# A change to a kernel

A Trainium2 kernel in raw Bass. Each change is traced through the code before it is run; then its result is given, and at the end why.

## The inputs

From the reference program:

~~~python
D_MODEL = 1024
BATCH = 1
SEQ = 256
DEPTH = 1
CONV_WIDTH = 512
CONV_KERNEL = 31
N_HEADS = 8
QK_NOPE_DIM = 64
QK_ROPE_DIM = 32
V_HEAD_DIM = 64
Q_LORA_RANK = 384
KV_LORA_RANK = 256
ROPE_THETA = 10000.0
Q_BLOCK = 128
QK_HEAD_DIM = QK_NOPE_DIM + QK_ROPE_DIM
MLA_WIDTH = N_HEADS * V_HEAD_DIM
D_FF = 2816
FFN_KERNEL = 3
N_BRANCHES = 2
NORM_EPS = 1e-6
IN_SPLITS = (2 * CONV_WIDTH, Q_LORA_RANK, KV_LORA_RANK, QK_ROPE_DIM, N_BRANCHES * D_MODEL)
D_IN = 2 * CONV_WIDTH + Q_LORA_RANK + KV_LORA_RANK + QK_ROPE_DIM + N_BRANCHES * D_MODEL
DEPTH_2 = 2
CHUNK = 64
RMS_EPS = 1e-6
POOL_WINDOWS = (2, 4, 8, 16)
N_POOL_GROUPS = len(POOL_WINDOWS)
POOL_WIDTH = D_MODEL // 2
POOL_GROUP = POOL_WIDTH // N_POOL_GROUPS
CONV_CH = D_MODEL // 2
CONV_K = 3
MIX_IN0 = POOL_WIDTH + 3 * CONV_CH
HEAD_DIM = 64
N_Q_HEADS = D_MODEL // HEAD_DIM
N_KV_HEADS = 2
Q_PER_KV = N_Q_HEADS // N_KV_HEADS
WINDOW = 128
WINDOW_CHUNKS = -(-WINDOW // CHUNK)
N_BUCKETS = 32
MAX_DISTANCE = 128
def setup_inputs(seed=0):
    out = dict(first_inputs(seed))
    for name, value in second_inputs(seed + 1).items():
        if name != "x":
            out[name + "_2"] = value
    return out
def setup_inputs(seed=0):
    import zlib
    import numpy as np
    out = dict(_drawn_inputs(seed))
    spreads = {}
    factors = {'conv_ln_b': 2.702,
     'q_norm_g': 8.0,
     'kv_norm_g': 3.246,
     'ev_norm_ffn_2': 3.09,
     'od_norm_mix_2': 3.952,
     'od_sinks_2': 64.0,
     'od_b_o_2': 10.242,
     'od_norm_ffn_2': 2.67,
     'final_norm_2': 23.222,
     'od_b_qkv_2': 3.76}
    for name, (base, spread) in spreads.items():
        noise = np.random.default_rng([zlib.crc32(name.encode()), seed]).standard_normal(out[name].shape)
        drawn = base * np.exp(spread * noise) if base else spread * noise
        out[name] = __import__('jax').numpy.asarray(drawn.astype(out[name].dtype))
    for name, factor in factors.items():
        out[name] = (out[name] * factor).astype(out[name].dtype)
    return out
~~~

## The kernel

This version passes the check below. Parts that the changes do not touch are left out, as marked.

~~~python
import concourse.bass as bass
from concourse import mybir
from contextlib import ExitStack
import numpy as np
P = 128
T = 256
D = 1024
KD = D // P
CW = 512
TAPS = 31
PADC = TAPS // 2
QR, KVR = 384, 256
# ... lines 13 to 22 left out
NS = 3
# ... lines 24 to 48 left out
def spread(first, count, before=0, after=0):
    return [-1] * before + list(range(first, first + count)) + [-1] * after
# ... lines 51 to 142 left out
PLAN = make_plan()
# ... lines 144 to 151 left out
def pieces():
    out = []
    for n, tiles in enumerate(PLAN.jobs):
        gs = sorted({g for g, _, _ in tiles})
# ... lines 156 to 159 left out
    for i, (n, mine, _, _) in enumerate(out):
# ... lines 161 to 175 left out
RELEASE = release_points()
# ... lines 177 to 181 left out
def moe_release(j):
# ... lines 183 to 185 left out
    return False, sum(not (k != "D" and h == 1) for k, _, h in MOE[:j + 1])
# ... lines 187 to 198 left out
CONSTS = [("ident", P), ("before", P), ("first_row", 2 * NE), ("jless", 64), ("inv_freq", 1), ("sign", 1),
          ("token", 4)]
CC = {}
# ... lines 202 to 215 left out
def program(nc, wall, x_d, params_d, consts_d, pos_d, onehot_d, relb_d, poolw_d, recip_d, fgain_d,
# ... lines 217 to 221 left out
    with ctx:
        top = [(nc.sbuf_base + 63) // 64 * 64]
        def place(name, shape, dt, at=None):
            size = (int(np.prod(shape[1:])) * 4 + 63) // 64 * 64
# ... lines 226 to 229 left out
            return nc.alloc_sbuf_tensor_at(name, shape, dt, offset=off)
        def sem(name):
            return ctx.enter_context(nc.semaphore(name))
# ... lines 233 to 251 left out
        ones = place("ones", [P, P], f32)
# ... lines 253 to 292 left out
        poolw = place("poolw", [P, 4, P], f32, 20 * KB)
        onehot = place("onehot", [32, 384], f32, 12 * KB + 256)
        relb = place("relb", [32, NH2], f32, 13 * KB + 768)
        ttab = place("ttab", [NH2, 384], f32, 14 * KB)
        pre = place("pre", [P, 2, T], f32, 0)
        z = place("z", [P, 4, T + 2], f32, 2 * KB)
        zc = place("zc", [P, 4, T], f32, 6 * KB + 128)
        PP = 16 + T
        pu = place("pu", [P, 4, PP], f32, 40 * KB)
        pa = place("pa", [P, PP], f32, 44 * KB + 512)
        pb_ = place("pb", [P, PP], f32, 45 * KB + 768)
        pooled = place("pooled", [P, 4, T], f32, 47 * KB)
        yb = place("yb", [P, 2, T], f32, 51 * KB)
        KX = 384
        oh2 = place("oh2", [P, KD, T], f32r, 0)
        ol2 = place("ol2", [P, KD, T], f32r, 8 * KB)
        btab = place("btab", [P, NH2, KX], f32, 24 * KB)
        q2 = place("q2", [P, KD, T], f32, 48 * KB)
        k2 = place("k2", [P, 4, T], f32, 56 * KB)
        v2 = place("v2", [P, 2, 512], f32, 60 * KB)
        kk = place("kk", [P, 3, T], f32, 64 * KB)
        s2 = place("s2", [P, 2, 2, KX], f32, 64 * KB)
        p2T = place("p2T", [P, 2, 2, KX], f32, 16 * KB)
        zeros = place("zeros", [P, D], f32, 20 * KB)
        xgh = place("xgh", [P, KD, P], f32r, 64)
        xgl = place("xgl", [P, KD, P], f32r, 4 * KB + 64)
        ath = place("ath", [P, 2, 4, P], f32r, 8 * KB + 64)
        atl = place("atl", [P, 2, 4, P], f32r, 12 * KB + 64)
        htm = place("htm", [P, 2, D], f32, 16 * KB + 64)
        xtm = place("xtm", [P, 2, D], f32, 24 * KB + 128)
        mgain = place("mgain", [P, D + P], f32, 64 * KB + 128)
        hrow = place("hrow", [P, 2, DW], f32, 56 * KB)
        fgain = place("fgain", [P, D], f32, 36 * KB)
        sg = place("sg", [P, 2, 512], f32, 40 * KB)
        act_ = place("act_", [P, 512], f32, 44 * KB)
        lg = place("lg", [P, 2, NE], f32, 46 * KB)
        rank = place("rank", [P, 2, NE], f32, 46 * KB + 64)
        ex = place("ex", [P, 2, NE], f32, 46 * KB + 128)
        rs = place("rs", [P, 16], f32, 46 * KB + 192)
        selm = place("selm", [P, 2, NE], f32, 46 * KB + 256)
        comb = place("comb", [P, 2, NE], f32, 46 * KB + 320)
        row = place("row", [P, 2, NE], f32, 46 * KB + 384)
        spill = place("spill", [P, 2, NE], f32, 46 * KB + 448)
        rr = place("rr", [P, 2, 2], f32, 46 * KB + 512)
        rsum = place("rsum", [P, 2], f32, 46 * KB + 576)
        idx = place("idx", [P, 4], i32, 46 * KB + 640)
        wrow = place("wrow", [P, 4], f32, 46 * KB + 704)
        cnt = place("cnt", [P, NE], f32, 46 * KB + 768)
        tabled = place("tabled", [P, 1], f32, 46 * KB + 832)
        table_ahead = place("table_ahead", [P, 1], f32, 46 * KB + 896)
        sel0 = place("sel0", [P, 2, P], f32, 32 * KB + 256)
        last = place("last", [P, 2, P], f32r, 33 * KB + 256)
        slot = place("slot", [P, 2], f32, 34 * KB + 256)
        cmp1 = place("cmp1", [P, 2, NE, NE], f32, 47 * KB)
        cmp2 = place("cmp2", [P, 2, NE, NE], f32, 47 * KB + 512)
        xgt = place("xgt", [P, D], f32, 48 * KB)
        ysb = place("ysb", [P, D], f32, 52 * KB)
        yrow1 = place("yrow1", [P, 2, D], f32, 56 * KB)
        yrow2 = place("yrow2", [P, 2, D], f32, 16 * KB + 64)
        outb = place("outb", [P, 2, D], f32, 0)
        ylh = place("ylh", [P, D], f32r, 48 * KB)
        yll = place("yll", [P, D], f32r, 8 * KB)
        junk = place("junk", [P, D], f32, 40 * KB)
        psum = ctx.enter_context(nc.psum_tensor("psum", [P, 8, 512], f32))
        bank = [psum[:, i, :] for i in range(8)]
        ident = con[:, CC["ident"]:CC["ident"] + P]
        before = con[:, CC["before"]:CC["before"] + P]
        first_row = con[:, CC["first_row"]:CC["first_row"] + 2 * NE]
        rows0 = mgain[:, D:D + P]
        def pcol(name, i):
            return par[:, COL[name] + i:COL[name] + i + 1]
        w_loaded = [sem(f"w_loaded{i}") for i in range(NW)]
        hi_done, lo_done = sem("hi_done"), sem("lo_done")
        jobs_done = sem("jobs_done")
# ... lines 367 to 373 stand in the diff
        var_done, std_done = sem("var_done"), sem("std_done")
        summed, pool_step = sem("summed"), sem("pool_step")
        sq2_done, summed2 = sem("sq2_done"), sem("summed2")
        var2_done, rsq_done, rstd_sqrt = sem("var2_done"), sem("rsq_done"), sem("rstd_sqrt")
        norm_done, values_turned = sem("norm_done"), sem("values_turned")
        table_loaded, f_side, f_pool = sem("table_loaded"), sem("f_side"), sem("f_pool")
        h_hi, h_lo = sem("h_hi"), sem("h_lo")
        xg1_done, values_zeroed = sem("xg1_done"), sem("values_zeroed")
        lat_normed = sem("lat_normed")
        ln_silu, ln_hi, ln_lo = sem("ln_silu"), sem("ln_hi"), sem("ln_lo")
        o_hi, o_lo = sem("o_hi"), sem("o_lo")
        m_sum, m_hi, m_lo = sem("m_sum"), sem("m_hi"), sem("m_lo")
        f_hi, f_lo = sem("f_hi"), sem("f_lo")
        f_act, f_prod, f_tap, f_acc = sem("f_act"), sem("f_prod"), sem("f_tap"), sem("f_acc")
        vstep, astep = sem("vstep"), sem("astep")
        gate_sig, glu_done, gates_sig = sem("gate_sig"), sem("glu_done"), sem("gates_sig")
        conv_step, xc_done, xn_done = sem("conv_step"), sem("xc_done"), sem("xn_done")
        ang_ready, rope_sin, rope_ready = sem("ang_ready"), sem("rope_sin"), sem("rope_ready")
        ang_step = sem("ang_step")
        s_done, neg_done, exp_done, prob_done = sem("s_done"), sem("neg_done"), sem("exp_done"), sem("prob_done")
        max_done = sem("max_done")
        keys_zeroed, key_biased, query_biased = sem("keys_zeroed"), sem("key_biased"), sem("query_biased")
        value_biased = sem("value_biased")
        tr_done, pt_done, pv_done = sem("tr_done"), sem("pt_done"), sem("pv_done")
        x_new, biased, pads_set = sem("x_new"), sem("biased"), sem("pads_set")
        pre_done, z_done, u_copied = sem("pre_done"), sem("z_done"), sem("u_copied")
        pooled_done, pool_mm, yb_done = sem("pooled_done"), sem("pool_mm"), sem("yb_done")
        y_hi, y_lo, p_hi, p_lo = sem("y_hi"), sem("y_lo"), sem("p_hi"), sem("p_lo")
        edges_set, window_step = sem("edges_set"), sem("window_step")
        table_mm, table_out, table_rep, bias_ready = sem("table_mm"), sem("table_out"), sem("table_rep"), sem("bias_ready")
        bias_rest = sem("bias_rest")
        xtm_mm, xtm_out, xtm_sq = sem("xtm_mm"), sem("xtm_out"), sem("xtm_sq")
        tok_var, tok_std, h_rows = sem("tok_var"), sem("tok_std"), sem("h_rows")
        h_first, rows_scaled = sem("h_first"), sem("rows_scaled")
        logit_mm, routed_max, routed_exp = sem("logit_mm"), sem("routed_max"), sem("routed_exp")
        rank_done, slot_mm, flag_ready, idx_ready = sem("rank_done"), sem("slot_mm"), sem("flag_ready"), sem("idx_ready")
        sel_ready = sem("sel_ready")
        zeros_set, rows_zeroed, dispatched = sem("zeros_set"), sem("rows_zeroed"), sem("dispatched")
        xg_loaded, xgt_mm, xg_hi, xg_lo = sem("xg_loaded"), sem("xgt_mm"), sem("xg_hi"), sem("xg_lo")
        gu_done, parts_used = sem("gu_done"), sem("parts_used")
        silu_done, prod_done = sem("silu_done"), sem("prod_done")
        t_done, at_hi, at_lo = sem("t_done"), sem("at_hi"), sem("at_lo")
        y_out, y_stored, rows_ready = sem("y_out"), sem("y_stored"), sem("rows_ready")
        slot_loaded, last_ready = sem("slot_loaded"), sem("last_ready")
        picked, row_added, last_hi, last_lo = sem("picked"), sem("row_added"), sem("last_hi"), sem("last_lo")
        row_back = [sem(f"row_back{i}") for i in range(4)]
        gains_loaded, added = sem("gains_loaded"), sem("added")
        fin_sq, fin_var, fin_std = sem("fin_sq"), sem("fin_var"), sem("fin_std")
        fin_rstd, fin_out, stored = sem("fin_rstd"), sem("fin_out"), sem("stored")
        block = ctx.enter_context(nc.Block())
        def wait_job(eng, n):
            eng.wait_ge(jobs_done, n + 1)
        def wait_drained(eng, n):
            if n in TAKEN:
                eng.wait_ge(x_new, TAKEN[n])
            else:
                eng.wait_ge(drained[n % 4], ON_BANK[n])
        def jb(n):
            return bank[n % 4][:, 0:T]
        def wait_release(eng, g):
            kind, count = RELEASE[g]
            eng.wait_ge(jobs_done if kind == "job" else granules_used, count)
        @block.sync
        def _(sp):
            sp.dma_start(xres[:], x_d).then_inc(x_loaded, 16)
            sp.dma_start(wraw[:, 0, 0:GW // 2], wall[0, :, 0:GW // 2]).then_inc(first_loaded, 16)
            sp.dma_start(wraw[:, 0, GW // 2:GW], wall[0, :, GW // 2:GW]).then_inc(w_loaded[0], 16)
            sp.dma_start(wraw[:, 1, :], wall[1, :, :]).then_inc(w_loaded[1], 16)
            sp.dma_start(par[:, KD:NPARAM], params_d[:, KD:NPARAM]).then_inc(par_loaded, 16)
            sp.dma_start(con[:], consts_d).then_inc(con_loaded, 16)
            sp.dma_start(posi[:], pos_d).then_inc(con_loaded, 16)
            for g in range(2, GD + 2):
                if g >= NW:
                    if g - NW in WHOLE:
                        wait_release(sp, g - NW)
                    else:
                        sp.wait_ge(lo_done, TURN[g - NW] + 1)
                sp.dma_start(wraw[:, g % NW, :], wall[g, :, :]).then_inc(w_loaded[g % NW], 16)
            def load_expert(E, back, last=False):
                for j in range(2, BODY + 2):
                    g = GD + j
                    if j == 12:
                        sp.wait_ge(y_out, E * 2 + 2)
                        sp.dma_start(rows_out[bass.ds(E * P, P), :], ysb[:]).then_inc(y_stored, 16)
                    if last and j == 20:
                        sp.dma_start(slot[:], rows_in[NE * P:(NE + 1) * P, D:DW]).then_inc(slot_loaded, 16)
                        sp.wait_ge(y_stored, NE * 16 + 16)
                        sp.sem_inc(rows_ready, 1)
                    if j == 30:
                        sp.wait_ge(dispatched, 64)
                        sp.wait_ge(xgt_mm, E * 2 + 2)
                        sp.dma_start(xgt[:], rows_in[bass.ds(E * P + 2 * P, P), 0:D]).then_inc(xg_loaded, 16)
                    sp.wait_ge(lo_done, E * BODY + (GS + j - NW + 1))
                    sp.dma_start(wraw[:, g % NW, :],
                                 wall[bass.ds(E * BODY + (g - back * BODY), 1), :, :].rearrange("g p n -> (g p) n")
                                 ).then_inc(w_loaded[g % NW], 16)
            with sp.Fori(0, NE - 1) as E:
                load_expert(E, 0)
            sp.wait_ge(flag_ready, 1)
            over = sp.value_load(flag[0:1, 0:1])
            with sp.If(over > 0):
                load_expert(NE - 1, 0)
                with sp.Fori(NE, 2 * NE) as E:
                    load_expert(E, NE)
                sp.dma_start(slot[:], rows_in[2 * NE * P:(2 * NE + 1) * P, D:DW]).then_inc(slot_loaded, 16)
                sp.wait_ge(y_stored, 2 * NE * 16 + 16)
                sp.sem_inc(rows_ready, 1)
            with sp.Else():
                load_expert(NE - 1, 0, True)
            for t in range(2):
                sp.wait_ge(fin_out, t + 1)
                sp.dma_start(out_d[t * P:(t + 1) * P, :], outb[:, t, :]).then_inc(stored, 16)
            sp.wait_ge(stored, 32)
# ... lines 487 to 492 stand in the diff
            def sum_squares(first):
                for c in range(1, KD):
                    pool.wait_ge(sq_done, first + c + 1)
                    if c == 1:
                        if steps[0]:
                            pool.wait_ge(stat_done, STAT_OF[first])
                        add(ssum[:], sq[:, 0, :], sq[:, 1, :], pool_step)
                    else:
                        pool.wait_ge(pool_step, steps[0])
                        add(ssum[:], ssum[:], sq[:, c, :], summed if c == KD - 1 else pool_step)
                    steps[0] += c < KD - 1
            sum_squares(SQ["x"])
            turned_by = [0]
            def angle(ins):
                ins.then_inc(ang_step, 1)
                turned_by[0] += 1
                pool.wait_ge(ang_step, turned_by[0])
            po = nc.gpsimd
            a0, a1, a2 = ang[:, 0, :], ang[:, 1, :], ang[:, 2, :]
            pool.wait_ge(con_loaded, 32)
            angle(po.tensor_copy(a0, posi[:]))
            angle(po.tensor_scalar(a0, a0, con[:, CC["inv_freq"]:CC["inv_freq"] + 1], None, MUL))
            MAGIC = 12582912.0
            angle(po.tensor_scalar(a1, a0, float(1 / (2 * np.pi)), MAGIC, MUL, ADD))
            angle(po.tensor_scalar(a1, a1, MAGIC, None, SUB))
            two_pi = 2 * np.pi
            c1 = 6.28125
            c2 = float(np.float32(round((two_pi - c1) * 2 ** 22) / 2 ** 22))
            c3 = float(np.float32(two_pi - c1 - c2))
            for part in (c1, c2, c3):
                angle(po.tensor_scalar(a2, a1, -part, None, MUL))
                angle(po.tensor_tensor(a0, a2, a0, ADD))
            PI = 3.1415925
            angle(po.tensor_scalar(a1, a0, PI, -PI, ALU.min, MAX))
            po.tensor_scalar(a2, a1, 0.0, None, MAX)
            angle(po.tensor_scalar(a0, a1, 0.0, None, ALU.min))
            angle(po.tensor_tensor(a2, a2, a0, SUB))
            po.tensor_scalar(a2, a2, -1.0, float(np.pi / 2), MUL, ADD).then_inc(ang_ready, 1)
            pool.wait_ge(rope_sin, 2)
            pool.memset(tq[0:64, :], 1.0)
            angle(po.tensor_copy(cosb[:], ropet[:, 1, :]))
            angle(po.tensor_scalar(sinb[:], ropet[:, 0, :], con[:, CC["sign"]:CC["sign"] + 1], None, MUL))
            po.tensor_copy(tq[64:96, :], cosb[64:96, :])
            po.tensor_copy(tq[96:128, :], sinb[96:128, :]).then_inc(rope_ready, 1)
            pool.wait_ge(rope_ready, 1)
            pool.wait_ge(stat_done, 3)
            pool.memset(vpad1[:], 0.0).then_inc(values_zeroed, 1)
            pool.wait_ge(m_sum, KD)
            pool.dma_start(onehot[:], onehot_d).then_inc(table_loaded, 16)
            pool.dma_start(relb[:], relb_d).then_inc(table_loaded, 16)
            sum_squares(SQ["h2"])
            pool.memset(zeros[:], 0.0).then_inc(zeros_set, 1)
            pool.wait_ge(zeros_set, 1)
            pool.dma_start(rows_in[P:, D:DW].rearrange("(b p) d -> p b d", p=P),
                           zeros[:, 0:DW - D].rearrange("p (a d) -> p a d", a=1).broadcast_to([P, 2 * NE + 1, DW - D])
                           ).then_inc(rows_zeroed, 16)
            pool.dma_start(rows_in[P:, 0:D].rearrange("(b p) d -> p b d", p=P),
                           zeros[:].rearrange("p (a d) -> p a d", a=1).broadcast_to([P, 2 * NE + 1, D])
                           ).then_inc(rows_zeroed, 16)
            pool.dma_start(rows_out[NE * P:, :].rearrange("(b p) d -> p b d", p=P),
                           zeros[:].rearrange("p (a d) -> p a d", a=1).broadcast_to([P, NE + 1, D])
                           ).then_inc(rows_zeroed, 16)
            for i in range(2 * NF):
                pool.wait_ge(f_side, i + 1)
                add(facc[:, i // 2 % 2, i % 2, :], facc[:, i // 2 % 2, i % 2, :], fside[:, i // 2 % 2, i % 2, :], f_pool)
            pool.wait_ge(f_pool, 2 * NF)
            pool.wait_ge(rows_zeroed, 48)
            pool.dma_start(recip[:], recip_d).then_inc(late, 16)
            pool.dma_start(poolw[:], poolw_d).then_inc(late, 16)
            pool.wait_ge(table_out, 1)
            pool.dma_start(scratch.rearrange("q h r -> h q r"),
                           ttab[:].rearrange("h (a r) -> h a r", a=1).broadcast_to([NH2, P, 384])
                           ).then_inc(table_rep, 16)
            for c in range(KD):
# ... lines 567 to 609 left out
            for first_head in (0, NH2 // 2):
                for part, first, cols, src in ((low, 0, slice(128, 320), 127), (high, 64, slice(192, KX), 127 + 64),
                                               (low, 0, slice(0, 64), 255), (high, 64, slice(0, 128), 255)):
                    width = cols.stop - cols.start
                    pool.dma_start(btab[part, first_head:first_head + NH2 // 2, cols],
                                   bass.AP(scratch.tensor, first * skew + src + first_head * 384,
# ... lines 616 to 645 left out
        def _(pe):
# ... lines 647 to 662 left out
                    once(lo_done, TURN[g] + 1)
                    if ready is not None:
                        once(*ready(k))
                    s = TURN[g] % NS
                    first_k, last_k = k == PLAN.jobs[n][0][2], k == PLAN.jobs[n][last][2]
                    if moving is None:
                        mm = three(jb(n), whi[:, s, off:off + P], wlo[:, s, off:off + P], xh[:, k, :], xl[:, k, :],
                                   first_k, last_k)
                    else:
                        t = slice(moving * P, moving * P + P)
                        mm = three(bank[n % 4][:, :], xh[:, k, t], xl[:, k, t], whi[:, s, off:off + 512],
                                   wlo[:, s, off:off + 512], first_k, last_k)
                if ends_job:
                    mm.then_inc(jobs_done, 1)
                elif ends_granule:
                    mm.then_inc(granules_used, 1)
            at_piece = [0]
            def job(n, xh, xl, ready=None, moving=None):
                while at_piece[0] < len(PIECES) and PIECES[at_piece[0]][0] == n:
                    piece(at_piece[0], xh, xl, ready, moving)
                    at_piece[0] += 1
            def whole_job(n, x, ready):
                if n >= 4:
                    wait_drained(pe, n - 4)
                for g, off, k in PLAN.jobs[n]:
                    once(first_loaded, 16)
                    if n:
                        once(w_loaded[g % NW], 16 * (g // NW + 1))
                    once(*ready(k))
                    mm = nc.tensor.matmul(jb(n), wraw[:, g % NW, off:off + P], x[:, k, :], start=(k == 0),
                                          stop=(k == PLAN.jobs[n][-1][2]))
                mm.then_inc(jobs_done, 1)
                at_piece[0] += 1
            def whole_values(t):
                n = AT["v1"] + t
                wait_drained(pe, n - 4)
                for g, off, k in PLAN.jobs[n]:
                    once(w_loaded[g % NW], 16 * (g // NW + 1))
                    once(lat_normed, 3 + k + 1)
                    mm = nc.tensor.matmul(bank[n % 4][:, :], lat[:, 3 + k, t * P:(t + 1) * P],
                                          wraw[:, g % NW, off:off + 512], start=(k == 0), stop=(k == 1))
                mm.then_inc(jobs_done, 1)
                at_piece[0] += 1
            def job_pair(n, xh, xl, ready):
                for last in (False, True):
                    for m in (n, n + 1):
                        if not last:
                            wait_drained(pe, m - 4)
                        for g, off, k in PLAN.jobs[m][KD - 1:] if last else PLAN.jobs[m][:KD - 1]:
                            once(lo_done, TURN[g] + 1)
                            once(*ready(k))
                            s = TURN[g] % NS
                            mm = three(jb(m), whi[:, s, off:off + P], wlo[:, s, off:off + P], xh[:, k, :], xl[:, k, :],
                                       k == 0, k == KD - 1)
                        if last:
                            mm.then_inc(jobs_done, 1)
                at_piece[0] += 2
            def sums(chunks, ready, b=7):
                if stat[0] and b == 7:
                    pe.wait_ge(stat_read, stat[0])
                for c, chunk in enumerate(chunks):
                    pe.wait_ge(*ready(c))
                    mm = nc.tensor.matmul(bank[b][:, 0:T], ones[:], chunk, start=(c == 0), stop=(c == len(chunks) - 1))
                mm.then_inc(stat_done, 1)
                stat[0] += 1
            def squares(n, first):
                sums([sq[:, c, :] for c in range(n)], lambda c: (sq_done, first + c + 1))
            def rehearsed(count):
                pe.wait_ge(stat_read, stat[0])
                pe.wait_ge(summed, count)
                nc.tensor.matmul(bank[7][:, 0:T], ones[:], ssum[:], start=True, stop=True)
            def summed_squares(count):
                sums([ssum[:]], lambda c: (summed, count))
            pe.wait_ge(ones_set, 1)
# ... lines 737 to 742 stand in the diff
            whole_job(3, xg1, lambda k: (xg1_done, k + 1))
            for n in range(4, AT["latent"] + 5):
                job(n, ah, al, first)
            pe.wait_ge(con_loaded, 32)
            for n in range(5, 7):
                job(AT["latent"] + n, ah, al)
            squares(3, SQ["q"])
            job(GJ[0], ah, al)
            squares_kv = [sq[:, 3 + c, :] for c in range(2)]
            sums(squares_kv, lambda c: (sq_done, SQ["kv"] + c + 1), 6)
            for j in range(1, 5):
                job(GJ[j], ah, al)
            for t in range(2):
                whole_values(t)
            def project(h):
                whole_job(HJ[h], lat, lambda k: (lat_normed, k + 1))
                whole_job(HJ[h] + 1, lat[:, 3:5, :], lambda k: (lat_normed, 3 + k + 1))
            def scores(h):
                wait_drained(pe, HJ[h] + 1)
                if h >= 2:
                    pe.wait_ge(exp_done, 2 * h - 2)
                for t in range(2):
                    mm = nc.tensor.matmul(bank[4 + 3 * (h % 2)][:, t * T:(t + 1) * T], qhd[:, h % 3, t * P:(t + 1) * P],
                                          khd[:, h % 3, :], start=True, stop=True)
                mm.then_inc(s_done, 1)
            def flip(h):
                pe.wait_ge(prob_done, 2 * h + 2)
                if h:
                    pe.wait_ge(pt_done, h)
                for kt in range(2):
                    for t in range(2):
                        mm = nc.tensor.transpose(bank[5][:, kt * T + t * P:kt * T + (t + 1) * P],
                                                 prob[:, h % 2, t, kt * P:(kt + 1) * P], ident)
                mm.then_inc(tr_done, 1)
            def weigh(p):
                pe.wait_ge(pt_done, 2 * p + 2)
                if p:
                    pe.wait_ge(o_lo, p)
                for a in range(2):
                    for kt in range(2):
                        mm = nc.tensor.matmul(bank[6][:, 0:T], vpad1[:, kt, (2 * p + a) * P:(2 * p + a + 1) * P],
                                              probT[:, a, kt, :], start=(a == 0 and kt == 0), stop=(a == 1 and kt == 1))
                mm.then_inc(pv_done, 1)
            def gate(j):
                whole_job(GJ[j], xg1, lambda k: (xg1_done, k + 1))
            for h in range(0, 3):
                project(h)
            scores(0); gate(5); scores(1); gate(6); flip(0); scores(2)
            project(3); project(4); flip(1); scores(3)
            project(5); weigh(0); gate(7); flip(2); scores(4)
            gate(8); flip(3); scores(5)
            project(6); weigh(1); project(7); flip(4); scores(6)
            gate(9); flip(5); scores(7)
            gate(10); weigh(2); flip(6); gate(11); flip(7); gate(12); weigh(3)
            sums([acc[:, c, :] for c in range(4)], lambda c: (conv_step, 4 * TAPS))
            gate(13)
            squares(4, SQ["ln"])
            gate(14)
            gate(15)
            for i in range(KD):
                job(AT["mla_out"] + i, oh, ol, lambda k: (o_lo, k + 1))
            for i in range(KD):
                job(AT["conv_out"] + i, lnh, lnl, lambda k: (ln_lo, k + 1))
            for i in range(KD):
                job(AT["w_out"] + i, mh, ml, lambda k: (m_lo, k + 1))
            job_pair(AT["up1"], ah, al, lambda k: (h_lo, KD + k + 1))
            rehearsed(2)
            summed_squares(2)
            for i in range(2, 2 * NF):
                job(AT["up1"] + i, ah, al)
            pe.wait_ge(table_loaded, 32)
            nc.tensor.matmul(bank[6][0:NH2, 0:384], relb[:, :], onehot[:, :], start=True, stop=True)
            nc.tensor.matmul(bank[6][0:NH2, 0:384], relb[:, :], onehot[:, :], start=True, stop=True).then_inc(table_mm, 1)
            for i in range(KD):
# ... lines 817 to 820 left out
            nc.tensor.matmul(bank[7][:, 0:T], ones[:], ssum[:], start=True, stop=True)
            pe.wait_ge(summed2, KD)
            nc.tensor.matmul(bank[7][:, T:2 * T], ones[:], rlat[:], start=True, stop=True).then_inc(stat_done, 1)
# ... lines 824 to 842 left out
            def mix_part(n, ks):
                if ks[0] == mixed[0]:
                    wait_drained(pe, n - 4)
                for k in ks:
                    g, off, _ = PLAN.jobs[n][k]
# ... lines 848 to 877 left out
            def turn_values():
                pe.wait_ge(value_biased, 1)
                for t in range(2):
                    mm = nc.tensor.transpose(bank[7][:, t * P:(t + 1) * P], kk[:, 2, t * P:(t + 1) * P], ident)
# ... lines 882 to 892 left out
            def flip2(p, a):
                pe.wait_ge(prob_done, 2 * NH1 + p + 1)
                pe.wait_ge(pt_done, NH1 + 2 * p + a)
                for b in range(3):
                    mm = nc.tensor.transpose(bank[6][:, b * P:(b + 1) * P], s2[:, p % 2, a, b * P:(b + 1) * P], ident)
# ... lines 898 to 901 left out
                vs = [v2[:, kt, (2 * (p // 4) + a) * P:(2 * (p // 4) + a + 1) * P] for a in range(2) for kt in range(2)]
                pt = p2T[:, p % 2, :, :]
                for a in range(2):
                    nc.tensor.matmul(bank[7][:, 0:P], vs[2 * a], pt[:, a, 0:P], start=(a == 0), stop=(a == 1))
                for a in range(2):
                    nc.tensor.matmul(bank[7][:, P:T], vs[2 * a], pt[:, a, P:T], start=(a == 0), stop=False)
                    mm = nc.tensor.matmul(bank[7][:, P:T], vs[2 * a + 1], pt[:, a, T:KX], start=False, stop=(a == 1))
                mm.then_inc(pv_done, 1)
            def output(i, k0, k1):
                n = AT["w_o"] + i
                if k0 == 0:
                    wait_drained(pe, n - 4)
                for g, off, k in PLAN.jobs[n][k0:k1]:
                    once(lo_done, TURN[g] + 1)
                    once(o_lo, 4 + k + 1)
                    s = TURN[g] % NS
                    mm = three(jb(n), whi[:, s, off:off + P], wlo[:, s, off:off + P], oh2[:, k, :], ol2[:, k, :],
                               k == 0, k == KD - 1)
                if k1 == KD:
                    mm.then_inc(jobs_done, 1)
                    at_piece[0] += 1
            for p in range(2):
                job(AT["q2"] + p, ah, al)
            turn_values()
            scores2(0)
            job(AT["q2"] + 2, ah, al)
            scores2(1)
            job(AT["q2"] + 3, ah, al)
            for p in range(4):
                if p:
                    scores2(p + 1)
                flip2(p, 0)
                if p:
                    weigh2(p - 1)
                flip2(p, 1)
                job(AT["q2"] + p + 4, ah, al)
            scores2(5)
            flip2(4, 0)
            weigh2(3)
            flip2(4, 1)
            output(0, 0, 3); output(1, 0, 3)
            scores2(6)
            weigh2(4)
            flip2(5, 0)
            output(0, 3, 4)
            flip2(5, 1)
            output(1, 3, 4)
            scores2(7)
            weigh2(5)
            output(0, 4, 5); output(1, 4, 5); output(2, 0, 5); output(3, 0, 5)
            flip2(6, 0)
            output(0, 5, 6)
            flip2(6, 1)
            output(1, 5, 6)
            weigh2(6)
            flip2(7, 0)
            output(2, 5, 6)
            flip2(7, 1)
            output(3, 5, 6)
            weigh2(7)
            for i in range(4):
                output(i, 6, 7)
            for i in range(4):
                output(i, 7, KD)
            def by_token(k):
                pe.wait_ge(x_new, TAKEN[AT["w_o"] + k])
                for t in range(2):
                    mm = nc.tensor.matmul(bank[6 + t][:, 0:NE], xres[:, k, t * P:(t + 1) * P], rgain[:, k, :],
                                          start=(k == 0), stop=(k == KD - 1))
                if k == KD - 1:
                    mm.then_inc(logit_mm, 1)
                if k == 4:
                    pe.wait_ge(xtm_out, 2)
                for t in range(2):
# ... lines 976 to 989 stand in the diff
            nc.tensor.matmul(count[:, 8:16], before, selm[:, 1, :], start=True, stop=False)
            nc.tensor.matmul(count[:, 8:16], ones[:], selm[:, 0, :], start=False, stop=True)
            nc.tensor.matmul(count[:, 16:24], ones[:], selm[:, 0, :], start=True, stop=False)
            nc.tensor.matmul(count[:, 16:24], ones[:], selm[:, 1, :], start=False, stop=True).then_inc(slot_mm, 1)
            def turn_inputs(E):
                pe.wait_ge(xg_loaded, E * 16 + 16)
                for half, b in ((0, 7), (1, 1)):
                    for c in range(4):
# ... lines 998 to 1005 stand in the diff
                if half:
                    pe.wait_ge(h_rows, 2)
                for c in range(4):
                    k = 4 * half + c
                    for t in range(2):
                        mm = nc.tensor.matmul(bank[b][:, c * P:(c + 1) * P], htm[:, t, k * P:(k + 1) * P], sel0[:, t, :],
                                              start=(t == 0), stop=(t == 1))
                mm.then_inc(xgt_mm, 1)
            def expert(E):
                def part(j, out, c, half, last):
                    s = (GS + j) % NS
                    pe.wait_ge(lo_done, E * BODY + (GS + j + 1))
                    for i in range(4):
                        k = 4 * half + i
                        w = slice(i * 512, (i + 1) * 512)
                        mm = three(out, xgh[:, k, :], xgl[:, k, :], whi[:, s, w], wlo[:, s, w], k == 0, k == 7)
                    mm.then_inc(gu_done if last else parts_used, 1)
                def turn(c):
                    pe.wait_ge(prod_done, E * FC + (c + 1))
                    for i in range(4):
                        mm = nc.tensor.transpose(bank[6][:, i * P:(i + 1) * P], act_[:, i * P:(i + 1) * P], ident)
                    mm.then_inc(t_done, 1)
                def down(j, c, half):
                    s = (GS + j) % NS
                    pe.wait_ge(at_lo, E * FC + (c + 1))
                    if c == 0 and half == 0:
                        pe.wait_ge(xtm_out, 4)
                        pe.wait_ge(y_out, E * 2 + 2)
                    pe.wait_ge(lo_done, E * BODY + (GS + j + 1))
                    for i in range(2):
                        k = 2 * half + i
                        for n in range(2):
                            w = slice(i * D + n * 512, i * D + (n + 1) * 512)
                            mm = three(bank[4 + n], ath[:, c % 2, k, :], atl[:, c % 2, k, :], whi[:, s, w], wlo[:, s, w],
                                       c == 0 and k == 0, c == FC - 1 and k == 3)
                    mm.then_inc(parts_used, 1)
                for j, (kind, c, half) in enumerate(MOE):
                    if j < 2:
                        pe.wait_ge(xg_lo, E * 2 + (half + 1))
                    if kind == "G":
                        if half == 0 and c >= 2:
                            pe.wait_ge(silu_done, E * FC + (c - 1))
                        part(j, bank[c % 2], c, half, half == 1)
                    elif kind == "U":
                        if half == 0 and c >= 1:
                            turn(c - 1)
                        if half == 0 and c >= 2:
                            pe.wait_ge(prod_done, E * FC + (c - 1))
                        part(j, bank[2 + c % 2], c, half, half == 1)
                    else:
                        if c == FC - 1 and half == 0:
                            pe.wait_ge(at_lo, E * FC + FC)
                            turn_inputs(E)
                        down(j, c, half)
                        if c == FC - 2 and half == 0:
                            turn(c + 1)
            with pe.Fori(0, NE) as E:
                expert(E)
            pe.wait_ge(flag_ready, 1)
            over = pe.value_load(flag[0:1, 0:1])
            with pe.If(over > 0):
                with pe.Fori(NE, 2 * NE) as E:
                    expert(E)
                pe.wait_ge(xg_lo, 4 * NE + 2)
            with pe.Else():
                pe.wait_ge(xg_lo, 2 * NE + 2)
            for _ in range(3):
                nc.tensor.matmul(bank[0][:, 0:P], ones[:], ident, start=True, stop=True)
            for t in range(2):
                pe.wait_ge(last_ready, t + 1)
                for n in range(2):
                    pe.wait_ge(last_lo, n + 1)
                    w = slice(n * 512, (n + 1) * 512)
                    nc.tensor.matmul(bank[2 * t + n], last[:, t, :], ylh[:, w], start=True, stop=False)
# ... lines 1080 to 1082 left out
        def _(act):
# ... lines 1084 to 1110 left out
            act.wait_ge(ones_set, 1)
            sc.activation(var[:, 0:1], ones[:, 0:1], ACT.Sqrt)
# ... lines 1113 to 1272 left out
            sc.activation(rlat[:, 0:1], ident[:, 0:1], ACT.Exp)
# ... lines 1274 to 1304 left out
            def weighed2(p):
                act.wait_ge(pv_done, 4 + p + 1)
                sc.activation(oh2[:, p, :], bank[7][:, 0:T], ACT.Copy).then_inc(o_hi, 1)
# ... lines 1308 to 1370 left out
            sc.activation(table_ahead[:], ident[:, 0:1], ACT.Silu)
# ... lines 1372 to 1383 left out
            def expert(E):
                def split(j):
# ... lines 1386 to 1390 left out
                    else:
                        by_group, count = moe_release(j - NS)
                        if by_group:
                            act.wait_ge(gu_done, E * 2 * FC + count)
                        else:
                            act.wait_ge(parts_used, E * PARTS + (count + PARTS))
# ... lines 1397 to 1402 left out
                def turned(c):
                    act.wait_ge(t_done, E * FC + (c + 1))
                    sc.activation(ath[:, c % 2, :, :].rearrange("p a b -> p (a b)"), bank[6], ACT.Copy).then_inc(at_hi, 1)
                sc.activation(tabled[:], ident[:, 0:1], ACT.Silu)
# ... lines 1407 to 1423 left out
            with act.If(over > 0):
                with act.Fori(NE, 2 * NE) as E:
                    expert(E)
                sc.activation(tabled[:], ident[:, 0:1], ACT.Sqrt)
                act.wait_ge(parts_used, 2 * NE * PARTS + PARTS)
            with act.Else():
                sc.activation(tabled[:], ident[:, 0:1], ACT.Sqrt)
# ... lines 1431 to 1440 left out
        def _(v):
# ... lines 1442 to 1474 left out
            def normalise(n, dst, src, gain, first, scale, done):
                for c in range(n):
                    ve.scalar_tensor_tensor(dst(c), src(c), pcol(gain, first + c), scale[:], MUL, MUL).then_inc(done, 1)
# ... lines 1478 to 1504 left out
            def conv(count):
                for _ in range(count):
# ... lines 1507 to 1826 left out
            def weighed2(p):
                v.wait_ge(o_hi, 4 + p + 1)
                lo(ol2[:, p, :], bank[7][:, 0:T], oh2[:, p, :]).then_inc(o_lo, 1)
# ... lines 1830 to 1957 left out
            def expert(E):
# ... lines 1959 to 1962 left out
                def turned(c):
                    v.wait_ge(at_hi, E * FC + (c + 1))
                    lo(atl[:, c % 2, :, :].rearrange("p a b -> p (a b)"), bank[6],
                       ath[:, c % 2, :, :].rearrange("p a b -> p (a b)")).then_inc(at_lo, 1)
# ... lines 1967 to 2047 left out
def pack_params(a):
    bqkv = a["od_b_qkv_2"][0]
    bk = np.stack([bqkv[1024 + kv * 64:1088 + kv * 64] for kv in (0, 0, 1, 1)])
    parts = {n: columns(a[n]) for n, _ in PARAMS if n in a}
# ... lines 2052 to 2056 left out
    return np.ascontiguousarray(np.concatenate([parts[n] for n, _ in PARAMS], axis=1))
def constants():
    c = np.zeros((P, NCONST), np.float32)
    r = np.arange(P)
    c[:, CC["ident"]:CC["ident"] + P] = np.eye(P)
# ... lines 2062 to 2082 left out
def kernel(**inputs):
# ... lines 2084 to 2104 left out
    args = [nc.dram_tensor(n, v.shape, mybir.dt.from_np(v.dtype), kind="ExternalInput").ap() for n, v in arrays.items()]
# ... lines 2106 to 2112 left out
~~~

## The check

Each version is built for the chip and then run in the instruction-level simulator with its race detector on. The run must end, and the outputs must be finite and agree with the reference within bounds. A version can fail by a data race, a semaphore race, a deadlock, NaN or inf, wrong values, a read of memory that it has not written, or a refusal by the build. The simulator fills memory that was never written with NaN and refuses most reads of bytes that still belong to an earlier tile.

## Change 1, to the kernel above

~~~diff
--- before.py
+++ after.py
@@ -367,7 +367,7 @@
         granules_used = sem("granules_used")
         drained = [sem(f"drained{i}") for i in range(4)]
         x_loaded, par_loaded, con_loaded = sem("x_loaded"), sem("par_loaded"), sem("con_loaded")
-        ones_set = sem("ones_set")
+        ones_set, fill_set = sem("ones_set"), sem("fill_set")
         gain_loaded, first_loaded = sem("gain_loaded"), sem("first_loaded")
         late = sem("late_loaded")
         sq_done, stat_done, stat_read = sem("sq_done"), sem("stat_done"), sem("stat_read")
@@ -487,6 +487,7 @@
         @block.gpsimd
         def _(pool):
             pool.memset(ones[:], 1.0).then_inc(ones_set, 1)
+            pool.memset(ath[:], 1.0).then_inc(fill_set, 1)
             steps = [0]
             def add(dst, a, b, done):
                 nc.gpsimd.tensor_tensor(dst, a, b, ADD).then_inc(done, 1)
@@ -737,6 +738,10 @@
             first = lambda k: (h_lo, k + 1)
             for _ in range(16):
                 nc.tensor.matmul(bank[5][:, 0:P], ones[:], ones[:], start=True, stop=True)
+            pe.wait_ge(fill_set, 1)
+            flat = ath[:].rearrange("p a k t -> p (a k t)")
+            for shift in (0, 0, 0, 8, 8, 4, 4):
+                nc.tensor.matmul(bank[5][:, :], flat[:, 896:1024], flat[:, shift:shift + 512], start=True, stop=True)
             for n in range(3):
                 whole_job(n, xg1, lambda k: (xg1_done, k + 1))
             summed_squares(1)
@@ -976,14 +981,29 @@
                     mm = nc.tensor.transpose(bank[4 + t][:, k % 4 * P:(k % 4 + 1) * P], xres[:, k, t * P:(t + 1) * P], ident)
                     if k % 4 == 3:
                         mm.then_inc(xtm_mm, 1)
+            def read_order(i):
+                flat = oh2[:].rearrange("p k t -> p (k t)")
+                if i < 3:
+                    return flat[:, 0:512].rearrange("p (a b c) -> p a b c", a=2, b=16)
+                if i < 6:
+                    return flat[:, 0:512].rearrange("p (a b c) -> p b a c", a=2, b=16)
+                if i < 9:
+                    return flat[:, 0:512].rearrange("p (b a c) -> p a b c", a=2, b=16)
+                if i < 12:
+                    return flat[:, 16:528].rearrange("p (a b c) -> p a b c", a=2, b=16)
+                return flat[:, 0:512].rearrange("p (a b c) -> p b a c", a=2, b=8)
+            def fill_products(count, first):
+                for i in range(first, first + count):
+                    rhs = read_order(i)
+                    out = bank[0][:, :].rearrange("p (a b c) -> p a b c", a=rhs.shape[1], b=rhs.shape[2])
+                    nc.tensor.matmul(out, ol2[:, 7, 0:P], rhs, start=True, stop=True)
             for i in range(KD):
                 if i >= 4:
                     job(AT["w_o"] + i, oh2, ol2, lambda k: (o_lo, 4 + k + 1))
                     for k in ((0, 1), (2, 3), (4,), (5, 6))[i - 4]:
                         by_token(k)
             by_token(KD - 1)
-            for _ in range(8):
-                nc.tensor.matmul(bank[0][:, 0:P], ones[:], ident, start=True, stop=True)
+            fill_products(8, 0)
             pe.wait_ge(rank_done, 1)
             count = bank[3][:, 32:32 + 3 * NE]
             nc.tensor.matmul(count[:, 0:8], before, selm[:, 0, :], start=True, stop=True)
@@ -998,8 +1018,7 @@
                         k = 4 * half + c
                         mm = nc.tensor.transpose(bank[b][:, c * P:(c + 1) * P], xgt[:, k * P:(k + 1) * P], ident)
                     mm.then_inc(xgt_mm, 1)
-            for _ in range(7):
-                nc.tensor.matmul(bank[0][:, 0:P], ones[:], ident, start=True, stop=True)
+            fill_products(7, 8)
             pe.wait_ge(h_first, 2)
             pe.wait_ge(sel_ready, 2)
             for half, b in ((0, 7), (1, 1)):
~~~

### Trace

1. The diff by hunk.
 - Semaphores: `fill_set` is created beside `ones_set`.
 - gpsimd: `pool.memset(ath[:], 1.0).then_inc(fill_set, 1)` is added after the `ones` memset. It touches `ath`, [P,2,4,P] f32r, at 8 KB + 64.
 - PE start: a wait on `fill_set`, then seven matmuls from `ath` into `bank[5][:, :]`.
 - PE before routing: `read_order` and `fill_products` are defined, and eight `ones` x `ident` matmuls on `bank[0][:, 0:P]` become `fill_products(8, 0)`.
 - PE before turning inputs: seven such matmuls become `fill_products(7, 8)`. These read `oh2` and `ol2` and write all of bank 0.

2. Semaphore `fill_set`. There is one increment, by the memset, and one wait, `pe.wait_ge(fill_set, 1)`. Nothing else uses the name. The increment is attached to the memset, which the Trainium skill says completes when all eight cores' writes have drained, so value 1 covers all 128 partitions. The wait does not depend on PE, because the gpsimd memsets come before any pool wait. No cycle forms. To the named semaphores printed, one more is added.

3. Shapes of the opening matmuls. `flat` has 2·4·128 = 1024 elements. The stationary operand is 896:1024, 128 columns. The moving operands are 0:512, 8:520 and 4:516, all within 1024. The output is 512 fp32, exactly one bank. Both operands are f32r and start at partition 0. Starts at 32 or 16 bytes past the base are multiples of 4. The bytes are written by the memset under the name `ath` before the read. Is f32r a legal memset dtype on gpsimd? The Trainium skill does not say; it is a 4-byte type holding 1.0, which any float32 rounding keeps. This remains a small build risk.

4. Bank 5 at the start. The sixteen preceding matmuls already write `bank[5][:, 0:P]` on the same engine, and matmuls complete in program order. The next printed writer is `flip(0)`, also PE, with `start=True` from an identity transpose. The printed reader of its result waits on `tr_done`, incremented after it. The wider columns 128:512 gain no other reader before that. All seven use `start=True`, so stale bits do not matter. Values are 128.0, finite.

5. Bytes 8 KB + 64 to 12 KB + 64 of the arena at the start. Does another early buffer live there? Later tenants printed are `zc` (6 KB + 128 to about 10 KB + 128), `ol2` (8 KB to 16 KB), `yll` (8 KB to 12 KB) and `pre`/`z` near them. They belong to the second layer, whose inputs follow many PE jobs. `ol2` is written only after `pv_done`, which PE increments far after the seven matmuls. The placements at lines 253 to 292 are left out, so an early tenant cannot be tested. For a first-layer tenant filled from a job result, `jobs_done` would follow the fillers in PE order; a tenant filled straight from x, such as `xg1`, would not be ordered. The printed lines do not put one there.

6. `fill_products(8, 0)`, operand shapes.
 - i = 0: elements 0:512 with a=2, b=16, c=16, view [P,2,16,16].
 - i = 3: `p b a c`, view [P,16,2,16]; the output splits with a=16, b=2, c=16, product 512.
 - i = 6: `(b a c)` permuted to `a b c`, view [P,2,16,16]; output 2·16·16.
 - i = 9 to 11: 16:528, 512 elements, within 2048.
 - i = 12 to 14: a=2, b=8, c=32, view [P,8,2,32]; output 8·2·32 = 512.
 Each has the partition dimension plus three free dimensions, which fits the 4-D operand the Trainium skill's SBUF page describes. The partition step stays one row, and no free dimension changes partition. Output views are plain contiguous splits of bank 0. Ranges cover i = 0..7 and 8..14, so every branch is used within its limits.

7. Written before read. `oh2[:, p, :]` is written by `weighed2(p)` on ACT and `ol2[:, p, :]` by the vector engine after `o_hi`. The reads take `oh2` chunks 0, 1 and part of 2, and `ol2[:, 7, 0:P]`. `output(i, 7, KD)` has already waited for `o_lo` at 4+7+1 = 12 on PE, which covers chunk 7 of both, and lower chunks are earlier. Dtypes are f32r on both sides, as in the w_o jobs.

8. Are those bytes overwritten while the fillers read? `oh2` 0:528 is bytes 0 to 2112. `xgh` starts at 64 and overlaps. It takes turned inputs after `xgt_mm`, whose increments in the first turning stand after `fill_products(7, 8)`. Matmuls complete in order, so a conversion waiting on them follows the reads. `outb` at 0 is the final output, much later. `ol2[:, 7, 0:P]` is 15 KB to 15.5 KB. `atl` (12 KB + 64 to 16 KB + 64) is written after `at_hi`, after `t_done`, after expert products. `ath` ends at 12 KB + 64, before it. `htm` starts at 16 KB + 64, beyond. Routing scratch sits at 46 KB and up, `sel0`, `last` and `slot` at 32 KB to 35 KB. `xgl` ends at 8 KB + 64. None meets the reads. `ttab` (14 KB to 15.5 KB) was read by the replicating DMA whose `table_rep` precedes the bias work, long before `ol2` exists.

9. Bank 0 across its new full width. The old fillers wrote only columns 0:128, so columns 128:256 are newly touched where a w_o job may still be drained. `by_token(KD - 1)` waits `x_new` at `TAKEN[AT["w_o"] + 7]`, the last job's drain, and the earlier drains count below it. The fillers come after. `count` sits in bank 3, logits in banks 6 and 7, `xtm` transposes in banks 4 and 5. The next use of bank 0 is the first expert "G" piece, on PE with k == 0 as the start. The filler's finite products are never read.

10. Removed matmuls carried no increments, and no waits went with them. The following `rank_done`, `h_first` and `sel_ready` waits are intact.

11. Weighing. Nothing printed yields a fault. The riskiest access is the early memset and read of `ath` against unseen early placements, then the f32r memset. For the late reads, `xgt_mm` after the fillers closes the `xgh` overlap. The forecast is that the version passes.

Verdict before the run: it passes the check (chance of passing: 77 in 100).

### Result

The version was refused by the build.

~~~text
AssertionError: memset: ap has dtype dt.float32r, which MEMSET cannot write (the compiler back end fails NEFF generation with NCC_IXCG864, an ISA check); memset a float32 bitcast of the access pattern instead, ap.bitcast(dt.float32), which fills it with the constant's float32 bits (a float32r matmul truncates the low 12 mantissa bits of whatever the tile holds)
  line 2129, in kernel: program(nc, *args, scratch, rows_in, rows_out, out)
  line 487, in program: @block.gpsimd
  line 490, in _: pool.memset(ath[:], 1.0).then_inc(fill_set, 1)
~~~

## Trying a fix

Step 3 left this as a build risk. The message refuses `pool.memset(ath[:], 1.0)` at line 490 because MEMSET cannot write `dt.float32r`. The added memset must name the same bytes as float32; a bitcast at its operand suffices, while `ath` keeps f32r for the matmuls. Other printed memsets built before.

~~~diff
--- before.py
+++ after.py
@@ -488,5 +488,5 @@
         def _(pool):
             pool.memset(ones[:], 1.0).then_inc(ones_set, 1)
-            pool.memset(ath[:], 1.0).then_inc(fill_set, 1)
+            pool.memset(ath[:].bitcast(f32), 1.0).then_inc(fill_set, 1)
             steps = [0]
             def add(dst, a, b, done):
~~~

The bitcast keeps the address and the 1024 elements per partition, so the memset is legal and the seven matmuls read 1.0, whose low mantissa bits are zero. No semaphore count and no space total changes. The refusal came before the rest was built, so two risks stay hidden: an early tenant at 8 KB + 64 in the left-out placements, and the rearranged operands of `fill_products`. Neither shows a fault in the printed lines, so a pass is the likelier result. Chance of passing: 80 in 100.

The patched version passed the check.

The run confirms that the bitcast removes the refusal and that no second fault lay behind it for the check; the patched version was not run on a chip. The patch cures the fault and gives up no part of the change and no overlap. The early use of the bytes of `ath` rests on left-out placements, as the forecast says. The hunks passed together, so none is proven alone.

## Why change 1 failed

The rule that decides the case comes from the message: a memset's output access pattern must have a dtype that MEMSET can write, and float32r is not one. The element size and the value stored do not enter into it. Before the change, the printed memsets filled `ones`, rows 0 to 63 of `tq`, `vpad1` and `zeros`; none of them wrote `ath`.

On a chip. The build refuses this version, so no program exists and nothing reaches a chip.

The trace in hindsight. Step 3 asked the right question, "Is f32r a legal memset dtype on gpsimd?", but let "a 4-byte type holding 1.0" stand in for legality of the instruction's output dtype. Step 11 ranked "then the f32r memset" below a possible overlap with early tenants, although a dtype refusal does not depend on any schedule. Its sentence "Nothing printed yields a fault" is false: the memset and the f32r placement of `ath` are both printed, and together they are the fault. Step 4 names a printed reader that waits on `tr_done`, but no wait on `tr_done` is printed. The order that steps 8 and 11 claim for the writes to `xgh` also rests on left-out lines, because neither those writes nor their wait on `xgt_mm` is printed.

The printed code offered a warning. The printed writers of `ath`, `ol2` and `oh2` are conversions, as in `sc.activation(ath[:, c % 2, :, :]...` and `lo(ol2[:, p, :], ...)`, while the memset targets whose placements are printed, `ones` and `zeros`, are f32.

Of the other steps, the semaphore count of step 2 and the operand shapes of step 6 hold, and the patched version leaves both as they were.

To carry over. When a change adds a memset, look up the declared dtype of the tile it fills: a float32r access pattern is refused for MEMSET, while a float32 bitcast of it is accepted.
